# A change to a kernel

A Trainium2 kernel in raw Bass for eight cores. Each change is traced through the code before it is run; then its result is given, and at the end why.

## The inputs

From the reference program:

~~~python
D_MODEL = 1024
BATCH = 2
SEQ = 8192
DEPTH = 1
BLOCK = 128
N_META = 16
N_LEAD = BLOCK
FIRST_VALID = N_LEAD - N_META
HEAD_DIM = 64
BRANCH_WIDTH = D_MODEL // 2
N_BRANCH = 2
SB_HEADS = BRANCH_WIDTH // HEAD_DIM
SW_HEADS = BRANCH_WIDTH // HEAD_DIM
SW_KV_HEADS = 2
SW_GROUP = SW_HEADS // SW_KV_HEADS
SW_KV_WIDTH = SW_KV_HEADS * HEAD_DIM
WINDOW = 128
N_BUCKETS = 32
MAX_DISTANCE = 128
RMS_EPS = 1e-6
SPLIT_SIZES = (
    BRANCH_WIDTH, BRANCH_WIDTH, BRANCH_WIDTH, BRANCH_WIDTH,
    BRANCH_WIDTH, SW_KV_WIDTH, SW_KV_WIDTH, BRANCH_WIDTH,
    N_BRANCH * D_MODEL,
)
PROJ_WIDTH = sum(SPLIT_SIZES)
SPLIT_POINTS = tuple(int(i) for i in np.cumsum(SPLIT_SIZES)[:-1])
def setup_inputs(seed: int = 0) -> dict:
    key = jax.random.key(seed)
    ks = jax.random.split(key, 11)
    f32 = jnp.float32
    x = jax.random.normal(ks[0], (BATCH, SEQ, D_MODEL), f32)
    meta = jax.random.normal(ks[1], (N_META, D_MODEL), f32)
    rel_bias = 0.5 * jax.random.normal(ks[2], (N_BUCKETS, SW_HEADS), f32)
    norm_w = 1.0 + 0.05 * jax.random.normal(ks[3], (DEPTH, D_MODEL), f32)
    w_in = jax.random.normal(ks[4], (DEPTH, D_MODEL, PROJ_WIDTH), f32) * D_MODEL ** -0.5
    q_gain = 1.0 + 0.05 * jax.random.normal(ks[5], (DEPTH, HEAD_DIM), f32)
    k_gain = 1.0 + 0.05 * jax.random.normal(ks[6], (DEPTH, HEAD_DIM), f32)
    sinks = 0.5 * jax.random.normal(ks[7], (DEPTH, SW_HEADS), f32)
    w_branch = jax.random.normal(ks[8], (DEPTH, N_BRANCH, BRANCH_WIDTH, D_MODEL), f32) * BRANCH_WIDTH ** -0.5
    w_out = jax.random.normal(ks[9], (DEPTH, D_MODEL, D_MODEL), f32) * D_MODEL ** -0.5
    return {"x": x, "meta": meta, "rel_bias": rel_bias, "norm_w": norm_w, "w_in": w_in,
            "q_gain": q_gain, "k_gain": k_gain, "sinks": sinks, "w_branch": w_branch,
            "w_out": w_out}
~~~

## The kernel

This version passes the check below. Parts that the changes do not touch are left out, as marked.

~~~python
import contextlib
import numpy as np
import ml_dtypes
import concourse.bass as bass
import concourse.mybir as mybir
from concourse.bass_utils import run_bass_kernel_spmd
F32 = mybir.dt.float32
BF16 = mybir.dt.bfloat16
AF = mybir.ActivationFunctionType
ALU = mybir.AluOpType
D = 1024
SEQ = 8192
LP = SEQ + 128
NBLK = LP // 128
NOWN = 16
TOWN = NOWN * 128
EPS = 1e-6
NEG = -30000.0
# ... lines 19 to 21 left out
def kc_view(t, n):
    return t.rearrange("p (kc c) -> p kc c", kc=n)
def build_program():
    nc = bass.Bass("TRN2", target_bir_lowering=False)
    dt = nc.dram_tensor
    T = Ctx()
    T.hT = dt("hT", [D, LP], F32, kind="ExternalInput").ap()
    T.hTo = dt("hTo", [D, TOWN], F32, kind="ExternalInput").ap()
    T.hTs = dt("hTs", [D, TOWN], F32, kind="ExternalInput").ap()
    T.xo = dt("xo", [TOWN, D], F32, kind="ExternalInput").ap()
    T.w_in = dt("w_in", [D, 5376], F32, kind="ExternalInput").ap()
    T.w_br = dt("w_br", [1024, D], F32, kind="ExternalInput").ap()
    T.w_out = dt("w_out", [D, D], F32, kind="ExternalInput").ap()
    T.nw = dt("nw", [128, 8], F32, kind="ExternalInput").ap()
    T.gains = dt("gains", [128, 2], F32, kind="ExternalInput").ap()
    T.sinkP = dt("sinkP", [128, 4], F32, kind="ExternalInput").ap()
# ... lines 38 to 44 stand in the diff
    T.qt_d = dt("qt_d", [4, 128, TOWN], BF16, kind="Internal").ap()
    T.qh_d = dt("qh_d", [4, 128, TOWN], BF16, kind="Internal").ap()
    T.kh_d = dt("kh_d", [2, 128, 2 * TOWN], BF16, kind="Internal").ap()
    T.vb_d = dt("vb_d", [128, 32 * 128], BF16, kind="Internal").ap()
    T.zas_d = dt("zas_d", [4, 128, TOWN], BF16, kind="Internal").ap()
    T.zbs_d = dt("zbs_d", [4, 128, TOWN], BF16, kind="Internal").ap()
    T.g_d = dt("g_d", [16, 128, TOWN], BF16, kind="Internal").ap()
    T.oa_d = dt("oa_d", [4, 128, TOWN], BF16, kind="Internal").ap()
    T.ob_d = dt("ob_d", [4, 128, TOWN], BF16, kind="Internal").ap()
    with contextlib.ExitStack() as gst, nc.allow_low_precision(reason="bf16 matmul operands by design"):
        T.sem = lambda name: gst.enter_context(nc.semaphore(name))
        phase1(nc, T)
        phase_sb(nc, T)
        phase_swa(nc, T)
        phase4(nc, T)
    return nc
def mm_group(pe, out, pairs):
    n = len(pairs)
    ins = None
    for i, (l, r) in enumerate(pairs):
        ins = pe.matmul(out, lhsT=l, rhs=r, start=(i == 0), stop=(i == n - 1))
    return ins
def phase1(nc, T):
    with contextlib.ExitStack() as st:
        sb = lambda name, shape, dtype: st.enter_context(nc.sbuf_tensor(name, shape, dtype))
        pt = lambda name, shape, dtype: st.enter_context(nc.psum_tensor(name, shape, dtype))
        cb = sb("cb", [128, 1024], BF16)
# ... lines 72 to 79 left out
        R = sb("R", [128, 2, 512], F32)
# ... lines 81 to 101 left out
        ld_cb, ld_nw, ld_gt = T.sem("ld_cb"), T.sem("ld_nw"), T.sem("ld_gt")
        ld_xs = [T.sem("ld_xs%d" % i) for i in range(2)]
        ld_w = [T.sem("ld_w%d" % i) for i in range(2)]
        gq_rdy, eps_rdy = T.sem("gq_rdy"), T.sem("eps_rdy")
        sq_rdy, psr_rdy, rl_rdy, r_rdy, xw_rdy = (T.sem(n) for n in ("sq_rdy", "psr_rdy", "rl_rdy", "r_rdy", "xw_rdy"))
        w_rdy = T.sem("w_rdy")
        grp_rdy, ev_dve, ev_act = T.sem("grp_rdy"), T.sem("ev_dve"), T.sem("ev_act")
        sq2_rdy, psn_rdy, exl_rdy, ex_rdy, nrm_rdy = (T.sem(n) for n in ("sq2_rdy", "psn_rdy", "exl_rdy", "ex_rdy", "nrm_rdy"))
        st_k = [[T.sem("st_k%d%d" % (i, pp)) for pp in range(4)] for i in range(2)]
        st_v = [T.sem("st_v%d" % i) for i in range(2)]
        st_fo = [T.sem("st_fo%d" % i) for i in range(2)]
        st_vb = [T.sem("st_vb%d" % i) for i in range(2)]
# ... lines 114 to 176 left out
        def sync_prog(e):
            def load_x(c):
# ... lines 179 to 183 left out
                e.dma_start(out=prep_view(xs, c), in_=src.rearrange("(kc p) t -> p kc t", p=128)[:, :, t0:t0 + n]).then_inc(ld_xs[pbuf[c]], 16)
            def load_w(i):
                col0, n = wloads[i]
                if i >= 2:
                    e.wait_ge(w_rdy, i - 1)
                e.dma_start(out=kc_view(wst[:, i % 2, 0:8 * n], 8),
                            in_=T.w_in.rearrange("(kc p) c -> p kc c", p=128)[:, :, col0:col0 + n]).then_inc(ld_w[i % 2], 16)
            e.dma_start(out=cb[:], in_=T.cst[:, :]).then_inc(ld_cb, 16)
# ... lines 192 to 204 left out
            for b in range(2):
                e.wait_ge(st_k[b][0], 16 * ((9 if b == 0 else 8) + 8))
                for pp in range(1, 4):
                    e.wait_ge(st_k[b][pp], 16 * (9 if b == 0 else 8))
# ... lines 209 to 211 left out
        def pool_prog(e):
            for ci in range(17):
                src, t0, n = preps[ci]
                b = ci % 2
                for pp in range(4):
                    e.wait_ge(ev_dve, evno[grp[("K", ci, pp)]])
                    e.dma_start(out=T.kt_d[pp, :, t0:t0 + n], in_=kto[:, b, pp * 512:pp * 512 + n]).then_inc(st_k[b][pp], 16)
                nb, blk0 = n // 128, t0 // 128
# ... lines 220 to 229 left out
            for tile in range(2):
                for tq in range(4):
                    for g in range(2):
                        m = nrm[("KB", tile, tq, g)]
                        e.wait_ge(nrm_rdy, m + 1)
                        c0 = tile * TOWN + tq * 512
                        e.dma_start(out=T.kh_d[g, :, c0:c0 + 512], in_=kto[:, m % 2, 0:512]).then_inc(st_k[m % 2][0], 16)
                    vb_b = (tile * 4 + tq) % 2
                    s0 = (tile * 16 + tq * 4) * 128
# ... lines 239 to 306 left out
        def dve_prog(e):
            def norm_x(c):
# ... lines 309 to 313 left out
                if c < 17 and p is not None:
                    nbp = preps[p][2] // 128
                    e.wait_ge(grp_rdy, grp[("V", p, nbp - 1)] + 1)
# ... lines 317 to 320 left out
                ins = None
                for kc in range(8):
                    ins = e.scalar_tensor_tensor(out=xv[:, kc, :], in0=xsv[:, kc, :], scalar=nwt[:, kc:kc + 1], in1=R[:, pbuf[c], 0:n],
                                                 op0=ALU.mult, op1=ALU.mult)
                ins.then_inc(xw_rdy, 1)
            def cast_w(i, dsts):
                n = wloads[i][1]
                e.wait_ge(ld_w[i % 2], 16 * (i // 2 + 1))
                ins = None
                for d in dsts:
                    ins = e.tensor_copy(out=d, in_=kc_view(wst[:, i % 2, 0:8 * n], 8))
                ins.then_inc(w_rdy, 1)
# ... lines 333 to 354 left out
            for ci in range(17):
                n = preps[ci][2]
                for pp in range(4):
                    i = grp[("K", ci, pp)]
                    if ci >= 2:
                        e.wait_ge(st_k[ci % 2][pp], 16 * (ci // 2))
                    e.wait_ge(grp_rdy, i + 1)
                    e.tensor_copy(out=kto[:, ci % 2, pp * 512:pp * 512 + n], in_=ps[:, i % 2, 0:n]).then_inc(ev_dve, 1)
# ... lines 363 to 391 left out
            for tile in range(2):
                for tq in range(4):
                    if tile == 0 and tq + 1 < 4:
                        norm_x(22 + tq)
                    for g in range(2):
# ... lines 397 to 399 left out
                        m0 = m - nrm[("KB", 0, 0, 0)]
                        e.wait_ge(st_k[m % 2][0], 16 * ((9 if m % 2 == 0 else 8) + m0 // 2))
                        if m0 == 0:
                            for b in range(2):
                                for pp in range(1, 4):
                                    e.wait_ge(st_k[b][pp], 16 * (9 if b == 0 else 8))
# ... lines 406 to 413 left out
        def act_prog(e):
            def rms_x(c):
# ... lines 416 to 425 left out
                e.activation(out=Rl[:, 0:n], in_=psr[:, 0:n], func=AF.Ln, bias=epsb[:, 0:1], scale=1.0 / D).then_inc(rl_rdy, 1)
# ... lines 427 to 429 left out
                e.activation(out=R[:, b, 0:n], in_=Rl[:, 0:n], func=AF.Exp, scale=-0.5).then_inc(r_rdy, 1)
            def head_rstd(key):
# ... lines 432 to 442 left out
                e.activation(out=ex[:, b, :], in_=ex[:, b, :], func=AF.Exp, scale=-0.5).then_inc(ex_rdy, 1)
# ... lines 444 to 456 left out
            for fi in range(NF):
                for tq in range(4):
# ... lines 459 to 462 left out
                    elif feats[fi][0] in ("silu", "sig"):
# ... lines 464 to 466 left out
                        e.activation(out=fo[:, fi % 2, tq * 512:(tq + 1) * 512], in_=ps[:, i % 2, :],
                                     func=AF.Sigmoid if feats[fi][0] == "sig" else AF.Silu).then_inc(ev_act, 1)
            rms_x(21)
            for tile in range(2):
                for tq in range(4):
                    if tile == 0 and tq + 1 < 4:
                        rms_x(22 + tq)
                    for g in range(2):
                        head_rstd(("KB", tile, tq, g))
        with nc.Block() as block:
            block.sync(sync_prog)
            block.gpsimd(pool_prog)
            block.tensor(pe_prog)
            block.vector(dve_prog)
            block.scalar(act_prog)
# ... lines 482 to 734 stand in the diff
            block.tensor(pe_prog)
            block.vector(dve_prog)
            block.scalar(act_prog)
def phase_swa(nc, T):
    with contextlib.ExitStack() as st:
        sb = lambda name, shape, dtype: st.enter_context(nc.sbuf_tensor(name, shape, dtype))
        pt = lambda name, shape, dtype: st.enter_context(nc.psum_tensor(name, shape, dtype))
        cb = sb("w_cb", [128, 1024], BF16)
        QH = sb("w_QH", [128, 8, TOWN], BF16)
        KH = sb("w_KH", [128, 2, 2 * TOWN], BF16)
        VB = sb("w_VB", [128, 32 * 128], BF16)
        BM = sb("w_BM", [128, 2, 2048], F32)
        swt = sb("w_swt", [128, 512], F32)
        sk = sb("w_sk", [128, 4], F32)
        esk = sb("w_esk", [128, 4], F32)
# ... lines 750 to 752 left out
        ObT = sb("w_ObT", [128, 4, TOWN], BF16)
        lg = pt("w_lg", [128, 2, 1024], F32)
        OD = pt("w_OD", [128, 2, 512], F32)
        ones64 = cb[:, 384:448]
        units = [(k, g) for k in range(NOWN) for g in range(2)]
        NU = len(units)
        ld_c3, qhz_rdy, ld_qh, ld_kh, ld_vb, ld_sw, ld_sk = (T.sem("w_" + n) for n in ("ld_c3", "qhz_rdy", "ld_qh", "ld_kh", "ld_vb", "ld_sw", "ld_sk"))
        ld_bm = [T.sem("w_ld_bm%d" % i) for i in range(2)]
        esk_rdy, bm_rdy, lg_rdy, lgs_rdy, p_rdy, od_rdy, den_rdy, dnl_rdy, dnr_rdy, ob_rdy, st_ob = (T.sem("w_" + n) for n in (
            "esk_rdy", "bm_rdy", "lg_rdy", "lgs_rdy", "p_rdy", "od_rdy", "den_rdy", "dnl_rdy", "dnr_rdy", "ob_rdy", "st_ob"))
        def sync_prog(e):
            e.dma_start(out=cb[:], in_=T.cst[:, :]).then_inc(ld_c3, 16)
            e.wait_ge(qhz_rdy, 1)
            for pq in range(4):
                for rh in range(2):
                    e.dma_start(out=QH[rh * 64:(rh + 1) * 64, pq * 2 + rh, :], in_=T.qh_d[pq, rh * 64:(rh + 1) * 64, :]).then_inc(ld_qh, 16)
# ... lines 769 to 776 left out
            for pq in range(4):
                e.dma_start(out=T.ob_d[pq], in_=ObT[:, pq, :]).then_inc(st_ob, 16)
            e.wait_ge(st_ob, 16 * 4)
        def pe_prog(e):
            def logits(ui):
# ... lines 782 to 785 left out
                ins = None
                for hl in range(4):
                    h = 4 * g + hl
                    for tile in range(2):
                        ins = e.matmul(lg[:, lb, (hl * 2 + tile) * 128:(hl * 2 + tile + 1) * 128],
                                       lhsT=KH[:, g, tile * TOWN + k * 128:tile * TOWN + (k + 1) * 128],
                                       rhs=QH[:, h, k * 128:(k + 1) * 128], start=True, stop=True)
                ins.then_inc(lg_rdy, 1)
            def values(ui):
                k, g = units[ui]
                lb = ui % 2
                e.wait_ge(p_rdy, ui + 1)
                if ui >= 2:
                    e.wait_ge(ob_rdy, ui - 1)
                ins = None
                for hl in range(4):
                    pql, rh = hl // 2, hl % 2
                    for tile in range(2):
                        slot = tile * 16 + k
                        rhs = P[:, lb, (hl * 2 + tile) * 128:(hl * 2 + tile + 1) * 128]
                        e.matmul(OD[rh * 64:(rh + 1) * 64, lb, pql * 128:(pql + 1) * 128],
                                 lhsT=VB[:, slot * 128 + g * 64:slot * 128 + (g + 1) * 64], rhs=rhs,
                                 start=(tile == 0 and pql == 0), stop=True, tile_position=(0, rh * 64), skip_group_check=True)
                        ins = e.matmul(OD[rh * 64:(rh + 1) * 64, lb, 256 + pql * 128:256 + (pql + 1) * 128], lhsT=ones64, rhs=rhs,
                                       start=False, stop=True, tile_position=(0, rh * 64), skip_group_check=True)
                ins.then_inc(od_rdy, 1)
# ... lines 812 to 821 left out
        def dve_prog(e):
            def add_bias(ui):
# ... lines 824 to 828 left out
                e.tensor_tensor(out=lgs[:, lb, :], in0=lg[:, lb, :], in1=BM[:, 1 if k == 0 else 0, g * 1024:(g + 1) * 1024], op=ALU.add).then_inc(lgs_rdy, 1)
            e.memset(QH[:], 0.0).then_inc(qhz_rdy, 1)
            e.wait_ge(ld_sw, 16)
            for var in range(2):
                e.wait_ge(ld_bm[var], 16)
                ins = None
                for h in range(8):
                    ins = e.tensor_tensor(out=BM[:, var, h * 256:(h + 1) * 256], in0=BM[:, var, h * 256:(h + 1) * 256],
                                          in1=swt[:, var * 256:(var + 1) * 256], op=ALU.add)
                ins.then_inc(bm_rdy, 1)
# ... lines 839 to 841 left out
            for ui in range(NU):
# ... lines 843 to 849 left out
                ins = None
                for pql in range(2):
                    ins = e.tensor_scalar(out=dn[:, lb, pql * 128:(pql + 1) * 128], in0=OD[:, lb, 256 + pql * 128:256 + (pql + 1) * 128],
                                          scalar1=esk[:, 2 * g + pql:2 * g + pql + 1], scalar2=None, op0=ALU.add)
                ins.then_inc(den_rdy, 1)
                e.wait_ge(dnr_rdy, ui + 1)
                for pql in range(2):
                    ins = e.tensor_tensor(out=ObT[:, 2 * g + pql, k * 128:(k + 1) * 128], in0=OD[:, lb, pql * 128:(pql + 1) * 128],
                                          in1=dn[:, lb, pql * 128:(pql + 1) * 128], op=ALU.mult)
                ins.then_inc(ob_rdy, 1)
        def act_prog(e):
            def expo(ui):
# ... lines 862 to 865 left out
                e.activation(out=P[:, lb, :], in_=lgs[:, lb, :], func=AF.Exp).then_inc(p_rdy, 1)
            e.wait_ge(ld_sk, 16)
            e.activation(out=esk[:], in_=sk[:], func=AF.Exp).then_inc(esk_rdy, 1)
            expo(0)
            for ui in range(NU):
# ... lines 871 to 876 left out
                e.activation(out=dn[:, lb, :], in_=dn[:, lb, :], func=AF.Exp, scale=-1.0).then_inc(dnr_rdy, 1)
# ... lines 878 to 882 left out
def phase4(nc, T):
    with contextlib.ExitStack() as st:
        sb = lambda name, shape, dtype: st.enter_context(nc.sbuf_tensor(name, shape, dtype))
        pt = lambda name, shape, dtype: st.enter_context(nc.psum_tensor(name, shape, dtype))
# ... lines 887 to 897 left out
        py = pt("f_py", [128, 4, 512], F32)
# ... lines 899 to 901 left out
        ld_w4 = [T.sem("f_ld_w%d" % i) for i in range(2)]
        w4_rdy, br_rdy, y_rdy, m1_rdy, m2_rdy, mg_rdy, o_rdy, ot_rdy = (T.sem("f_" + n) for n in (
            "w4_rdy", "br_rdy", "y_rdy", "m1_rdy", "m2_rdy", "mg_rdy", "o_rdy", "ot_rdy"))
        ld_oz = [T.sem("f_ld_oz%d" % i) for i in range(2)]
        ld_gg = [T.sem("f_ld_gg%d" % i) for i in range(2)]
        ld_xt = [T.sem("f_ld_xt%d" % i) for i in range(2)]
        st_out = [T.sem("f_st_out%d" % i) for i in range(2)]
# ... lines 909 to 933 left out
        def pool_prog(e):
            for tq in range(4):
# ... lines 936 to 941 left out
                for dc in range(8):
# ... lines 943 to 946 left out
                    e.tensor_tensor(out=mgv[:, dc, :], in0=m1[:, dc % 2, :], in1=m2[:, dc % 2, :], op=ALU.add).then_inc(mg_rdy, 1)
        def pe_prog(e):
            e.wait_ge(w4_rdy, 4)
            for tq in range(4):
                brv, mgv = view(br, tq, 8), view(mg, tq, 8)
                e.wait_ge(br_rdy, tq + 1)
                for dc in range(8):
                    n = 8 * tq + dc
                    for brn in range(2):
                        if n >= 2:
                            e.wait_ge(m1_rdy if brn == 0 else m2_rdy, n - 1)
                        mm_group(e, py[:, (dc % 2) * 2 + brn, :],
                                 [(Wbv[:, brn * 4 + cc, dc * 128:(dc + 1) * 128], brv[:, brn * 4 + cc, :]) for cc in range(4)]).then_inc(y_rdy, 1)
# ... lines 960 to 968 left out
        def dve_prog(e):
# ... lines 970 to 973 left out
            for tq in range(4):
# ... lines 975 to 987 left out
                for tb in range(4):
                    for eh in range(2):
                        n = 8 * tq + tb * 2 + eh
                        e.wait_ge(o_rdy, n + 1)
                        e.tensor_tensor(out=xtv[:, tb, eh * 512:(eh + 1) * 512], in0=po[:, n % 2, :], in1=xtv[:, tb, eh * 512:(eh + 1) * 512], op=ALU.add).then_inc(ot_rdy, 1)
# ... lines 993 to 1010 left out
def host_prep(x, meta, rel_bias, norm_w, w_in, q_gain, k_gain, sinks, w_branch, w_out):
    f32 = np.float32
    x = np.asarray(x, f32)
    B = x.shape[0]
    hTs_b = []
# ... lines 1016 to 1027 left out
    for pq in range(4):
        sinkP[0:64, pq] = sk[2 * pq]
        sinkP[64:128, pq] = sk[2 * pq + 1]
    s_i = np.arange(128)[:, None]
    t_i = np.arange(128)[None, :]
    rel0 = 128 + t_i - s_i
    rel1 = t_i - s_i
    rb = np.asarray(rel_bias, f32)
    biasG = np.zeros((128, 8, 2, 128), f32)
    for h in range(8):
        biasG[:, h, 0, :] = rb[_t5_buckets(rel0), h]
        biasG[:, h, 1, :] = rb[_t5_buckets(rel1), h]
    vis0 = (rel0 < 128)
    vis1 = (rel1 >= 0)
    swm_gen = np.stack([np.where(vis0, 0.0, NEG), np.where(vis1, 0.0, NEG)], axis=1).astype(f32)
    cst = np.zeros((128, 1024), f32)
    jj = np.arange(128)[:, None]
    ss = np.arange(128)[None, :]
    cst[:, 0:128] = np.eye(128)
    cst[:, 128:256] = np.where(jj >= ss, -1.0, 0.0)
    cst[:, 256:384] = np.where(jj < ss, -1.0, 0.0)
    cst[:, 384:512] = 1.0
    cst[:, 512:576] = 1.0
    cst[:, 640 + 64:768] = 1.0
# ... lines 1052 to 1082 stand in the diff
    nc = build_program()
    res = run_bass_kernel_spmd(nc, in_maps, core_ids=list(range(8)))
    B = 2
    outp = np.zeros((B, SEQ, D), np.float32)
    for c in range(8):
        b, j = c // 4, c % 4
        o = np.asarray(res.results[c]["out"], np.float32)
        for k in range(NOWN):
            n = 4 * k + 1 + j
            outp[b, (n - 1) * 128:n * 128] = o[k * 128:(k + 1) * 128]
    return outp
~~~

## The check

Each version is built for the chip and then run in the instruction-level simulator with its race detector on. The run must end, and the outputs must be finite and agree with the reference within bounds. A version can fail by a data race, a semaphore race, a deadlock, NaN or inf, wrong values, a read of memory that it has not written, or a refusal by the build. The simulator fills memory that was never written with NaN and refuses most reads of bytes that still belong to an earlier tile.

## Change 1, to the kernel above

~~~diff
--- before.py
+++ after.py
@@ -38,7 +38,7 @@
     T.biasG = dt("biasG", [128, 2048], F32, kind="ExternalInput").ap()
     T.swm = dt("swm", [128, 512], F32, kind="ExternalInput").ap()
     T.cst = dt("cst", [128, 1024], BF16, kind="ExternalInput").ap()
-    T.sbm = dt("sbm", [128, 9 * 1024], BF16, kind="ExternalInput").ap()
+    T.cst2 = dt("cst2", [128, 512], BF16, kind="ExternalInput").ap()
     T.out = dt("out", [TOWN, D], F32, kind="ExternalOutput").ap()
     T.kt_d = dt("kt_d", [4, 128, LP], BF16, kind="Internal").ap()
     T.v_d = dt("v_d", [128, NBLK * 512], BF16, kind="Internal").ap()
@@ -482,253 +482,305 @@
 def phase_sb(nc, T):
     with contextlib.ExitStack() as st:
         sb = lambda name, shape, dtype: st.enter_context(nc.sbuf_tensor(name, shape, dtype))
-        pt = lambda name, shape, dtype: st.enter_context(nc.psum_tensor(name, shape, dtype))
-        NB = 4
-        NR = 5
-        NZ = 4
+        NBMAX = 25
+        RS = 26
+        NK = 8
+        NV = 3
         cb = sb("b_cb", [128, 1024], BF16)
-        mb = sb("b_mb", [128, 9 * 1024], BF16)
-        KTr = sb("b_KTr", [128, NR, 2 * NB * 128], BF16)
-        Vr = sb("b_Vr", [128, NR, NB * 256], BF16)
-        QT = sb("b_QT", [128, 8, TOWN], BF16)
-        zs = sb("b_zs", [128, NZ, NB * 1024], F32)
-        Lp = sb("b_Lp", [128, 3, NB * 1024], BF16)
-        W = sb("b_W", [128, 3, NB * 1024], BF16)
-        oo = sb("b_oo", [128, 2, 512], BF16)
-        zA = pt("b_zA", [128, 2, 1024], F32)
-        B = pt("b_B", [128, 1024], F32)
-        O2 = pt("b_O", [128, 2, 512], F32)
+        cs2 = sb("b_cs2", [128, 512], BF16)
+        QT = sb("b_QT", [128, 4, TOWN], BF16)
+        KT = sb("b_KT", [128, NK, 4 * 512], BF16)
+        V = sb("b_V", [128, NV, 4 * 512], BF16)
+        LW = sb("b_LW", [128, RS, 2048], BF16)
+        CS = sb("b_CS", [128, NBMAX, 512], BF16)
+        base = sb("b_base", [128, 512], F32)
+        Oacc = sb("b_Oacc", [128, 1024], F32)
+        oo = sb("b_oo", [128, 2, 1024], BF16)
+        warm = sb("b_warm", [128, 2], F32)
+        Z = st.enter_context(nc.psum_tensor("b_Z", [128, 8 * 512], F32))
         ident = cb[:, 0:128]
         negTri = cb[:, 128:256]
-        negRest = cb[:, 256:384]
-        ld_c2, ld_mb, qz_rdy, ld_q = T.sem("ld_c2"), T.sem("ld_mb"), T.sem("qz_rdy"), T.sem("ld_q")
-        ld_k = [T.sem("ld_k%d" % i) for i in range(NR)]
-        ld_v = [T.sem("ld_v%d" % i) for i in range(NR)]
-        z_rdy, zs_rdy, lp_rdy, tri_rdy, rest_rdy, arg_rdy, w_rdy, av_rdy, oo_rdy = (T.sem("b_" + n) for n in (
-            "z_rdy", "zs_rdy", "lp_rdy", "tri_rdy", "rest_rdy", "arg_rdy", "w_rdy", "av_rdy", "oo_rdy"))
-        st_oa = [[T.sem("st_oa%d%d" % (i, c)) for c in range(2)] for i in range(2)]
+        ind = cs2[:, 0:32]
+        negOnes = cs2[:, 128:256]
+        diag2 = cs2[:, 256:512]
+        O = Z[:, 4 * 512:6 * 512]
+        C = Z[:, 6 * 512:7 * 512]
+        ld_c2, ld_q = T.sem("ld_c2"), T.sem("ld_q")
+        ld_k = [T.sem("ld_k%d" % i) for i in range(NK)]
+        ld_v = [T.sem("ld_v%d" % i) for i in range(NV)]
+        za_rdy, lp_rdy, fold_rdy, cs_rdy, base_rdy, arg_rdy, w_rdy, av_rdy, oacc_rdy, oo_rdy = (T.sem("b_" + n) for n in (
+            "za_rdy", "lp_rdy", "fold_rdy", "cs_rdy", "base_rdy", "arg_rdy", "w_rdy", "av_rdy", "oacc_rdy", "oo_rdy"))
+        st_oa = [T.sem("st_oa%d" % i) for i in range(2)]
         steps = []
-        for hf in range(2):
-            for ip in range(8):
-                for kb in range(8 * ip + 8, -1, -1):
-                    act = [1] if kb > 8 * ip + 4 else [0, 1]
-                    kr = kb - (8 * ip + 1)
-                    mt = kr if kr >= 0 else (8 if kb == 0 else None)
-                    first = {c: (kb == (8 * ip + 8 if c == 1 else 8 * ip + 4)) for c in act}
-                    steps.append(dict(hf=hf, ip=ip, kb=kb, act=act, mt=mt, first=first, last=(kb == 0)))
         batches = []
-        for si, stp in enumerate(steps):
-            f0 = steps[batches[-1][0]] if batches else None
-            if batches and len(batches[-1]) < NB and f0["hf"] == stp["hf"] and f0["ip"] == stp["ip"] and f0["act"] == stp["act"]:
-                batches[-1].append(si)
-            else:
-                batches.append([si])
+        for ip in range(8):
+            n = 8 * ip + 9
+            parts = -(-n // NBMAX)
+            sizes = [n // parts + (1 if i < n % parts else 0) for i in range(parts)]
+            kb = n - 1
+            for pi, sz in enumerate(sizes):
+                bt = dict(ip=ip, s0=len(steps), n=sz, first=(pi == 0), last=(pi == parts - 1))
+                for i in range(sz):
+                    steps.append(dict(ip=ip, kb=kb, b=len(batches), i=i, half=(kb > 8 * ip + 4),
+                                      diag=(1 if kb == 8 * ip + 8 else 0 if kb == 8 * ip + 4 else None)))
+                    kb -= 1
+                batches.append(bt)
         nbt = len(batches)
-        place = {}
-        for bi, bt in enumerate(batches):
-            for j, si in enumerate(bt):
-                place[si] = (bi, j)
-        pair = {}
-        for si, stp in enumerate(steps):
-            for c in stp["act"]:
-                pair[(si, c)] = len(pair) + 1
-        pairs_of_batch = [pair[(bt[-1], steps[bt[-1]]["act"][-1])] for bt in batches]
-        unit = [stp["hf"] * 8 + stp["ip"] for stp in steps]
-        def bview(t, slot, bi):
-            bt = batches[bi]
-            lo, hi = (512, 1024) if steps[bt[0]]["act"] == [1] else (0, 1024)
-            return t[:, slot, :].rearrange("p (j c) -> p j c", c=1024)[:, 0:len(bt), lo:hi]
-        def kblock(si):
-            bi, j = place[si]
-            return steps[si]["kb"] - steps[batches[bi][-1]]["kb"]
+        chunks = []
+        for b, bt in enumerate(batches):
+            for i0 in range(0, bt["n"], 4):
+                m = min(4, bt["n"] - i0)
+                s0 = bt["s0"] + i0
+                for s in range(s0, s0 + m):
+                    steps[s]["chunk"] = len(chunks)
+                    steps[s]["j"] = steps[s]["kb"] - steps[s0 + m - 1]["kb"]
+                chunks.append(dict(b=b, s0=s0, m=m, lo=steps[s0 + m - 1]["kb"], end=s0 + m))
+        chunks_of = [[c for c in range(len(chunks)) if chunks[c]["b"] == b] for b in range(nbt)]
+        cs_no, base_no = {}, {}
+        for s, stp in enumerate(steps):
+            if not (stp["i"] == 0 and batches[stp["b"]]["first"]):
+                cs_no[s] = len(cs_no) + 1
+        for b, bt in enumerate(batches):
+            if not bt["last"]:
+                base_no[b] = len(base_no) + 1
+        fold_no = {}
+        for s, stp in enumerate(steps):
+            if stp["kb"] > 0:
+                fold_no[s] = len(fold_no) + 1
+        oacc_no = {}
+        for b, bt in enumerate(batches):
+            if not bt["last"]:
+                oacc_no[b] = len(oacc_no) + 1
+        def cols(t, nb, half):
+            if half:
+                return t.rearrange("p (m c t) -> p m c t", c=2, t=128)[:, :, 1, :]
+            return t
+        def first_pass_bank(x):
+            return Z[:, x * 1024:(x + 1) * 1024]
+        def second_pass_banks(s):
+            h = steps[s]["i"] % 2
+            return Z[:, h * 2048:(h + 1) * 2048]
         vsrc = T.v_d.rearrange("p (blk c) -> p blk c", c=512)
         def sync_prog(e):
-            def load_kv(bi):
-                bt = batches[bi]
-                hf = steps[bt[0]]["hf"]
-                kb_lo, kb_hi = steps[bt[-1]]["kb"], steps[bt[0]]["kb"]
-                nj = kb_hi - kb_lo + 1
-                slot = bi % NR
-                if bi >= NR:
-                    e.wait_ge(av_rdy, batches[bi - NR][-1] + 1)
-                e.dma_start(out=KTr[:, slot, :].rearrange("p (g t) -> p g t", g=2)[:, :, 0:nj * 128],
-                            in_=T.kt_d[2 * hf:2 * hf + 2, :, kb_lo * 128:(kb_hi + 1) * 128].rearrange("g p t -> p g t")).then_inc(ld_k[slot], 16)
-                e.dma_start(out=Vr[:, slot, 0:nj * 256].rearrange("p (j c) -> p j c", c=256),
-                            in_=vsrc[:, kb_lo:kb_hi + 1, hf * 256:(hf + 1) * 256]).then_inc(ld_v[slot], 16)
+            def load_k(c):
+                ch, slot = chunks[c], c % NK
+                if c >= NK:
+                    e.wait_ge(arg_rdy, chunks[c - NK]["end"])
+                e.dma_start(out=KT[:, slot, :].rearrange("p (g t) -> p g t", g=4)[:, :, 0:ch["m"] * 128],
+                            in_=T.kt_d[:, :, ch["lo"] * 128:(ch["lo"] + ch["m"]) * 128].rearrange("g p t -> p g t")).then_inc(ld_k[slot], 16)
+            def load_v(c):
+                ch, slot = chunks[c], c % NV
+                if c >= NV:
+                    e.wait_ge(av_rdy, chunks[c - NV]["end"])
+                e.dma_start(out=V[:, slot, 0:ch["m"] * 512].rearrange("p (j c) -> p j c", c=512),
+                            in_=vsrc[:, ch["lo"]:ch["lo"] + ch["m"], :]).then_inc(ld_v[slot], 16)
             e.dma_start(out=cb[:], in_=T.cst[:, :]).then_inc(ld_c2, 16)
-            for mt in range(3):
-                e.dma_start(out=mb[:, mt * 3072:(mt + 1) * 3072], in_=T.sbm[:, mt * 3072:(mt + 1) * 3072]).then_inc(ld_mb, 16)
-            e.wait_ge(qz_rdy, 1)
+            e.dma_start(out=cs2[:], in_=T.cst2[:, :]).then_inc(ld_c2, 16)
             for g in range(4):
-                for rh in range(2):
-                    e.dma_start(out=QT[rh * 64:(rh + 1) * 64, g * 2 + rh, :], in_=T.qt_d[g, rh * 64:(rh + 1) * 64, :]).then_inc(ld_q, 16)
-            for bi in range(nbt):
-                load_kv(bi)
+                e.dma_start(out=QT[:, g, :], in_=T.qt_d[g, :, :]).then_inc(ld_q, 16)
+            for b in range(nbt + 1):
+                kc = chunks_of[b] if b < nbt else []
+                vc = chunks_of[b - 1] if b >= 1 else []
+                for i in range(max(len(kc), len(vc))):
+                    if i < len(kc):
+                        load_k(kc[i])
+                    if i < len(vc):
+                        load_v(vc[i])
             for ob in range(2):
-                for c in range(2):
-                    e.wait_ge(st_oa[ob][c], 16 * 8)
+                e.wait_ge(st_oa[ob], 16 * 4)
         def pool_prog(e):
-            for hf in range(2):
-                for ip in range(8):
-                    un = hf * 8 + ip
-                    e.wait_ge(oo_rdy, un + 1)
-                    for c in range(2):
-                        k = 2 * ip + c
-                        e.dma_start(out=T.oa_d[2 * hf:2 * hf + 2, :, k * 128:(k + 1) * 128].rearrange("g p t -> p g t"),
-                                    in_=oo[:, un % 2, c * 256:(c + 1) * 256].rearrange("p (g t) -> p g t", g=2)).then_inc(st_oa[un % 2][c], 16)
+            for ip in range(8):
+                e.wait_ge(oo_rdy, ip + 1)
+                e.dma_start(out=T.oa_d[:, :, 2 * ip * 128:(2 * ip + 2) * 128].rearrange("g p t -> p g t"),
+                            in_=oo[:, ip % 2, :].rearrange("p (g t) -> p g t", g=4)).then_inc(st_oa[ip % 2], 16)
         def pe_prog(e):
-            def scores(si):
-                stp = steps[si]
-                zb = si % 2
-                bi, j = place[si]
-                slot, jb = bi % NR, kblock(si)
-                if j == 0:
-                    e.wait_ge(ld_k[slot], 16 * (bi // NR + 1))
-                if si >= 2:
-                    e.wait_ge(zs_rdy, si - 1)
+            def scores(s, z, x):
+                stp = steps[s]
+                slot, j = stp["chunk"] % NK, stp["j"]
+                q0 = 2 * stp["ip"] * 128
                 ins = None
-                for c in stp["act"]:
-                    k = 2 * stp["ip"] + c
-                    for hl in range(4):
-                        pp, rh = hl // 2, hl % 2
-                        qi = (stp["hf"] * 2 + pp) * 2 + rh
-                        ins = e.matmul(zA[:, zb, c * 512 + hl * 128:c * 512 + (hl + 1) * 128],
-                                       lhsT=KTr[:, slot, pp * NB * 128 + jb * 128:pp * NB * 128 + (jb + 1) * 128],
-                                       rhs=QT[:, qi, k * 128:(k + 1) * 128], start=(hl == 0), stop=True, skip_group_check=True)
-                    if stp["mt"] is not None:
-                        m0 = stp["mt"] * 1024 + c * 512
-                        ins = e.matmul(zA[:, zb, c * 512:(c + 1) * 512], lhsT=ident, rhs=mb[:, m0:m0 + 512],
-                                       start=False, stop=True, skip_group_check=True)
-                ins.then_inc(z_rdy, 1)
-            def tri(si, c):
-                bi, j = place[si]
-                if j == 0:
-                    e.wait_ge(lp_rdy, bi + 1)
-                if pair[(si, c)] >= 3 and steps[si]["first"][c]:
-                    e.wait_ge(arg_rdy, pair[(si, c)] - 1)
-                e.matmul(B[:, c * 512:(c + 1) * 512], lhsT=negTri, rhs=Lp[:, bi % 3, j * 1024 + c * 512:j * 1024 + (c + 1) * 512],
-                         start=steps[si]["first"][c], stop=True, skip_group_check=True).then_inc(tri_rdy, 1)
-            def rest(si, c):
-                bi, j = place[si]
-                e.wait_ge(arg_rdy, pair[(si, c)])
-                e.matmul(B[:, c * 512:(c + 1) * 512], lhsT=negRest, rhs=Lp[:, bi % 3, j * 1024 + c * 512:j * 1024 + (c + 1) * 512],
-                         start=False, stop=True, skip_group_check=True).then_inc(rest_rdy, 1)
-            def values(bi):
-                slot = bi % NR
-                e.wait_ge(w_rdy, bi + 1)
-                e.wait_ge(ld_v[slot], 16 * (bi // NR + 1))
-                for si in batches[bi]:
-                    stp = steps[si]
-                    j, jb = place[si][1], kblock(si)
-                    ob = stp["ip"] % 2
-                    if stp["kb"] == 8 * stp["ip"] + 8 and unit[si] >= 2:
-                        e.wait_ge(oo_rdy, unit[si] - 1)
-                    ins = None
-                    for c in stp["act"]:
-                        for hl in range(4):
-                            pp, rh = hl // 2, hl % 2
-                            ins = e.matmul(O2[rh * 64:(rh + 1) * 64, ob, c * 256 + pp * 128:c * 256 + (pp + 1) * 128],
-                                           lhsT=Vr[:, slot, jb * 256 + hl * 64:jb * 256 + (hl + 1) * 64],
-                                           rhs=W[:, bi % 3, j * 1024 + c * 512 + hl * 128:j * 1024 + c * 512 + (hl + 1) * 128],
-                                           start=(c == 1 and stp["first"][1] and pp == 0), stop=True,
-                                           tile_position=(0, rh * 64), skip_group_check=True)
-                    ins.then_inc(av_rdy, 1)
-            e.wait_ge(ld_c2, 16)
-            e.wait_ge(ld_mb, 48)
-            e.wait_ge(ld_q, 16 * 8)
-            for bi in range(2):
-                for si in batches[bi]:
-                    scores(si)
-            done = 0
-            for bi in range(nbt):
-                bt = batches[bi]
-                nxt = list(batches[bi + 2]) if bi + 2 < nbt else []
-                for idx, si in enumerate(bt):
-                    acts = steps[si]["act"]
-                    if idx == 0:
-                        for c in acts:
-                            tri(si, c)
-                    if nxt:
-                        scores(nxt.pop(0))
-                    for c in acts:
-                        rest(si, c)
-                        if idx + 1 < len(bt):
-                            tri(bt[idx + 1], c)
-                for sj in nxt:
-                    scores(sj)
-                if bi % 2 == 0 and bi >= 2:
-                    values(bi - 2)
-                    values(bi - 1)
-                    done = bi
-            for bi in range(done, nbt):
-                values(bi)
+                for pq in range(2):
+                    pp = 2 * x + pq
+                    for rh in range(2):
+                        c0 = (2 * x + rh) * 512 + pq * 256
+                        lo = 128 if stp["half"] else 0
+                        ins = e.matmul(z[:, c0 + lo:c0 + 256], lhsT=KT[rh * 64:(rh + 1) * 64, slot, pp * 512 + j * 128:pp * 512 + (j + 1) * 128],
+                                       rhs=QT[rh * 64:(rh + 1) * 64, pp, q0 + lo:q0 + 256], start=(pq == 0), stop=True, skip_group_check=True)
+                if stp["diag"] is not None:
+                    for rh in range(2):
+                        c0 = (2 * x + rh) * 512
+                        ins = e.matmul(z[:, c0:c0 + 512].rearrange("p (m c t) -> p m c t", c=2, t=128)[:, :, stp["diag"], :], lhsT=ident,
+                                       rhs=diag2.rearrange("p (m t) -> p m t", t=128), start=False, stop=True, skip_group_check=True)
+                return ins
+            def first_pass(s, x):
+                stp = steps[s]
+                if x == 0 and s == chunks[stp["chunk"]]["s0"]:
+                    e.wait_ge(ld_k[stp["chunk"] % NK], 16 * (stp["chunk"] // NK + 1))
+                if stp["i"] == 0:
+                    if x == 0 and s > 0:
+                        e.wait_ge(w_rdy, s)
+                else:
+                    e.wait_ge(lp_rdy, 2 * (s - 1) + x + 1)
+                scores(s, Z[:, 0:2048], x).then_inc(za_rdy, 1)
+            def fold(s):
+                stp = steps[s]
+                e.wait_ge(lp_rdy, 2 * s + 2)
+                if s in cs_no and stp["i"] > 0:
+                    e.wait_ge(cs_rdy, cs_no[s])
+                ins = None
+                for g in range(4):
+                    ins = e.matmul(cols(C[32 * g:32 * g + 32, :], 1, stp["half"]), lhsT=ind,
+                                   rhs=cols(LW[:, s % RS, g * 512:(g + 1) * 512], 1, stp["half"]),
+                                   start=(stp["i"] == 0), stop=True, tile_position=(0, 32 * g), skip_group_check=True)
+                ins.then_inc(fold_rdy, 1)
+            def tri(s, x):
+                stp = steps[s]
+                z = second_pass_banks(s)
+                for g in (2 * x, 2 * x + 1):
+                    ins = e.matmul(cols(z[:, g * 512:(g + 1) * 512], 1, stp["half"]), lhsT=negTri,
+                                   rhs=cols(LW[:, s % RS, g * 512:(g + 1) * 512], 1, stp["half"]), start=False, stop=True, skip_group_check=True)
+                return ins
+            def carry(s):
+                stp = steps[s]
+                z = second_pass_banks(s)
+                part = stp["half"] or (stp["diag"] == 0)
+                e.wait_ge(cs_rdy, cs_no[s])
+                for g in range(4):
+                    ins = e.matmul(cols(z[:, g * 512:(g + 1) * 512], 1, part), lhsT=negOnes[32 * g:32 * g + 32, :],
+                                   rhs=cols(CS[32 * g:32 * g + 32, stp["i"], :], 1, part), start=False, stop=True,
+                                   tile_position=(32 * g, 0), skip_group_check=True)
+                return ins
+            def values(s):
+                stp = steps[s]
+                bt = batches[stp["b"]]
+                slot, j = stp["chunk"] % NV, stp["j"]
+                if stp["i"] == 0:
+                    e.wait_ge(w_rdy, bt["s0"] + bt["n"])
+                if s == chunks[stp["chunk"]]["s0"]:
+                    e.wait_ge(ld_v[slot], 16 * (stp["chunk"] // NV + 1))
+                lo = 128 if stp["half"] else 0
+                for pp in range(4):
+                    for rh in range(2):
+                        c0 = (pp // 2) * 512 + (pp % 2) * 256
+                        w0 = (2 * (pp // 2) + rh) * 512 + (pp % 2) * 256
+                        h = 2 * pp + rh
+                        ins = e.matmul(O[rh * 64:(rh + 1) * 64, c0 + lo:c0 + 256], lhsT=V[:, slot, j * 512 + h * 64:j * 512 + (h + 1) * 64],
+                                       rhs=LW[:, s % RS, w0 + lo:w0 + 256], start=(stp["i"] == 0 and pp % 2 == 0), stop=True,
+                                       tile_position=(0, rh * 64), skip_group_check=True)
+                ins.then_inc(av_rdy, 1)
+            e.wait_ge(ld_c2, 32)
+            e.wait_ge(ld_q, 16 * 4)
+            for b, bt in enumerate(batches):
+                s0, n = bt["s0"], bt["n"]
+                prev = batches[b - 1] if b else None
+                av = 0
+                for i in range(n):
+                    s = s0 + i
+                    first_pass(s, 0)
+                    upto = (prev["n"] * (2 * i + 1)) // (2 * n) if prev else 0
+                    while av < upto:
+                        values(prev["s0"] + av)
+                        av += 1
+                    first_pass(s, 1)
+                    if i > 0:
+                        fold(s - 1)
+                    upto = (prev["n"] * (i + 1)) // n if prev else 0
+                    while av < upto:
+                        values(prev["s0"] + av)
+                        av += 1
+                last = s0 + n - 1
+                for i in range(n):
+                    s = s0 + i
+                    z = second_pass_banks(s)
+                    if i == 0:
+                        e.wait_ge(lp_rdy, 2 * last + 1)
+                    elif i == 1:
+                        if bt["last"]:
+                            e.wait_ge(cs_rdy, cs_no[last])
+                        else:
+                            e.wait_ge(base_rdy, base_no[b])
+                        if b and prev["last"]:
+                            e.wait_ge(oo_rdy, prev["ip"] + 1)
+                        elif b:
+                            e.wait_ge(oacc_rdy, oacc_no[b - 1])
+                    else:
+                        e.wait_ge(w_rdy, s - 1)
+                    scores(s, z, 0)
+                    tri(s, 0)
+                    if i == 0:
+                        e.wait_ge(lp_rdy, 2 * last + 2)
+                        if last in fold_no:
+                            fold(last)
+                    scores(s, z, 1)
+                    ins = tri(s, 1)
+                    if s in cs_no:
+                        ins = carry(s)
+                    ins.then_inc(arg_rdy, 1)
+            for s in range(batches[-1]["s0"], len(steps)):
+                values(s)
         def dve_prog(e):
-            def copy_z(si):
-                bi, j = place[si]
-                lo = 512 if steps[si]["act"] == [1] else 0
-                if bi >= NZ and j == 0:
-                    e.wait_ge(w_rdy, bi - NZ + 1)
-                e.wait_ge(z_rdy, si + 1)
-                e.tensor_copy(out=zs[:, bi % NZ, j * 1024 + lo:(j + 1) * 1024], in_=zA[:, si % 2, lo:1024]).then_inc(zs_rdy, 1)
-            def add_z(si, c):
-                bi, j = place[si]
-                zv = zs[:, bi % NZ, j * 1024 + c * 512:j * 1024 + (c + 1) * 512]
-                e.wait_ge(zs_rdy, si + 1)
-                e.wait_ge(tri_rdy, pair[(si, c)])
-                e.tensor_tensor(out=zv, in0=B[:, c * 512:(c + 1) * 512], in1=zv, op=ALU.add).then_inc(arg_rdy, 1)
-            def out_of(bi):
-                for si in batches[bi]:
-                    if steps[si]["last"]:
-                        un = unit[si]
-                        e.wait_ge(av_rdy, si + 1)
-                        if un >= 2:
-                            for c in range(2):
-                                e.wait_ge(st_oa[un % 2][c], 16 * (un // 2))
-                        e.tensor_copy(out=oo[:, un % 2, :], in_=O2[:, un % 2, :]).then_inc(oo_rdy, 1)
-            e.memset(QT[:], 0.0).then_inc(qz_rdy, 1)
-            for bi in range(2):
-                for si in batches[bi]:
-                    copy_z(si)
-            done = 0
-            for bi in range(nbt):
-                nxt = list(batches[bi + 2]) if bi + 2 < nbt else []
-                for si in batches[bi]:
-                    for c in steps[si]["act"]:
-                        add_z(si, c)
-                    if nxt:
-                        copy_z(nxt.pop(0))
-                for sj in nxt:
-                    copy_z(sj)
-                if bi % 2 == 0 and bi >= 2:
-                    out_of(bi - 2)
-                    out_of(bi - 1)
-                    done = bi
-            for bi in range(done, nbt):
-                out_of(bi)
+            def sums(b):
+                bt = batches[b]
+                s0, n = bt["s0"], bt["n"]
+                if not bt["first"]:
+                    e.wait_ge(arg_rdy, s0)
+                    e.wait_ge(base_rdy, base_no[b - 1])
+                    e.tensor_copy(out=CS[:, 0, :], in_=base[:]).then_inc(cs_rdy, 1)
+                elif b:
+                    e.wait_ge(arg_rdy, s0)
+                for i in range(1, n):
+                    s = s0 + i
+                    part = steps[s]["half"] or steps[s]["diag"] == 0
+                    e.wait_ge(fold_rdy, fold_no[s - 1])
+                    if bt["first"]:
+                        ins = e.tensor_copy(out=cols(CS[:, i, :], 1, part), in_=cols(C, 1, part))
+                    else:
+                        ins = e.tensor_tensor(out=CS[:, i, :], in0=C, in1=base[:], op=ALU.add)
+                    ins.then_inc(cs_rdy, 1)
+                if b:
+                    outputs(b - 1)
+                if not bt["last"]:
+                    e.wait_ge(fold_rdy, fold_no[s0 + n - 1])
+                    if bt["first"]:
+                        e.tensor_copy(out=base[:], in_=C).then_inc(base_rdy, 1)
+                    else:
+                        e.tensor_tensor(out=base[:], in0=C, in1=base[:], op=ALU.add).then_inc(base_rdy, 1)
+            def outputs(b):
+                bt = batches[b]
+                ip = bt["ip"]
+                e.wait_ge(av_rdy, bt["s0"] + bt["n"])
+                if bt["last"] and ip >= 2:
+                    e.wait_ge(st_oa[ip % 2], 16 * (ip // 2))
+                if not bt["first"]:
+                    e.wait_ge(oacc_rdy, oacc_no[b - 1])
+                if bt["first"] and bt["last"]:
+                    e.tensor_copy(out=oo[:, ip % 2, :], in_=O).then_inc(oo_rdy, 1)
+                elif bt["last"]:
+                    e.tensor_tensor(out=oo[:, ip % 2, :], in0=O, in1=Oacc[:], op=ALU.add).then_inc(oo_rdy, 1)
+                elif bt["first"]:
+                    e.tensor_copy(out=Oacc[:], in_=O).then_inc(oacc_rdy, 1)
+                else:
+                    e.tensor_tensor(out=Oacc[:], in0=O, in1=Oacc[:], op=ALU.add).then_inc(oacc_rdy, 1)
+            for b in range(nbt):
+                sums(b)
+            outputs(nbt - 1)
         def act_prog(e):
-            def softplus(bi):
-                e.wait_ge(zs_rdy, batches[bi][-1] + 1)
-                if bi >= 3:
-                    e.wait_ge(rest_rdy, pairs_of_batch[bi - 3])
-                e.activation(out=bview(Lp, bi % 3, bi), in_=bview(zs, bi % NZ, bi), func=AF.Softplus).then_inc(lp_rdy, 1)
-            def weight(bi):
-                e.wait_ge(arg_rdy, pairs_of_batch[bi])
-                if bi >= 3:
-                    e.wait_ge(av_rdy, batches[bi - 3][-1] + 1)
-                e.activation(out=bview(W, bi % 3, bi), in_=bview(zs, bi % NZ, bi), func=AF.Exp).then_inc(w_rdy, 1)
-            softplus(0)
-            lp_next, w_next = 1, 0
-            for bi in range(nbt):
-                if bi % 2 == 0:
-                    while lp_next < nbt and lp_next <= bi + 2:
-                        softplus(lp_next)
-                        lp_next += 1
-                else:
-                    while w_next <= bi:
-                        weight(w_next)
-                        w_next += 1
-            for bi in range(w_next, nbt):
-                weight(bi)
+            e.wait_ge(ld_c2, 32)
+            for b, bt in enumerate(batches):
+                e.activation(out=warm[:, 0:1], in_=cs2[:, 0:1], func=AF.Softplus)
+                for s in range(bt["s0"], bt["s0"] + bt["n"]):
+                    if s >= RS:
+                        e.wait_ge(av_rdy, s - RS + 1)
+                    for x in range(2):
+                        e.wait_ge(za_rdy, 2 * s + x + 1)
+                        half = steps[s]["half"]
+                        e.activation(out=cols(LW[:, s % RS, x * 1024:(x + 1) * 1024], 2, half), in_=cols(first_pass_bank(x), 2, half),
+                                     func=AF.Softplus).then_inc(lp_rdy, 1)
+                e.activation(out=warm[:, 1:2], in_=cs2[:, 0:1], func=AF.Exp)
+                for s in range(bt["s0"], bt["s0"] + bt["n"]):
+                    half = steps[s]["half"]
+                    e.wait_ge(arg_rdy, s + 1)
+                    e.activation(out=cols(LW[:, s % RS, :], 4, half), in_=cols(second_pass_banks(s), 4, half), func=AF.Exp).then_inc(w_rdy, 1)
         with nc.Block() as block:
             block.sync(sync_prog)
             block.gpsimd(pool_prog)
@@ -1052,31 +1104,29 @@
     cst[0:64, 768:832] = 1.0
     cst[64:128, 832:896] = 1.0
     cst_bf = cst.astype(ml_dtypes.bfloat16)
+    cst2 = np.zeros((128, 512), f32)
+    cst2[np.arange(128), np.arange(128) // 4] = 1.0
+    cst2[:, 128:256] = -1.0
+    cst2[:, 256:384] = np.where(s_i < t_i, 0.0, NEG)
+    cst2[:, 384:512] = cst2[:, 256:384]
+    cst2_bf = cst2.astype(ml_dtypes.bfloat16)
     in_maps = []
     for c in range(8):
         b, j = c // 4, c % 4
         own = [4 * k + 1 + j for k in range(NOWN)]
-        hT = hTs_b[b]
-        hTo = np.ascontiguousarray(np.concatenate([hT[:, n * 128:(n + 1) * 128] for n in own], axis=1))
-        hTs = np.ascontiguousarray(np.concatenate([hT[:, (n - 1) * 128:n * 128] for n in own], axis=1))
+        hT = np.zeros((D, LP), f32)
+        hT[:, (3 - j) * 128:] = hTs_b[b][:, 0:LP - (3 - j) * 128]
+        hTo = np.ascontiguousarray(np.concatenate([hT[:, (4 * k + 4) * 128:(4 * k + 5) * 128] for k in range(NOWN)], axis=1))
+        hTs = np.ascontiguousarray(np.concatenate([hT[:, (4 * k + 3) * 128:(4 * k + 4) * 128] for k in range(NOWN)], axis=1))
         xo = np.ascontiguousarray(np.concatenate([x[b, (n - 1) * 128:n * 128] for n in own], axis=0))
         swm = np.zeros((128, 2, 2, 128), f32)
         swm[:, 0] = swm_gen
         swm[:, 1] = swm_gen
         if own[0] == 1:
             swm[0:112, 1, 0, :] = NEG
-        sbm = np.zeros((128, 9, 2, 4, 128), f32)
-        for kr in range(8):
-            for cc in range(2):
-                d = kr - 4 * cc - j
-                if d > 0:
-                    sbm[:, kr, cc] = NEG
-                elif d == 0:
-                    sbm[:, kr, cc] = np.where(s_i < t_i, 0.0, NEG)[:, None, :]
-        sbm[0:112, 8] = NEG
         in_maps.append(dict(hT=hT, hTo=hTo, hTs=hTs, xo=xo, w_in=w_in0, w_br=w_br0, w_out=w_out0, nw=nw, gains=gains,
                             sinkP=sinkP, biasG=biasG.reshape(128, 2048), swm=swm.reshape(128, 512), cst=cst_bf,
-                            sbm=sbm.reshape(128, 9 * 1024).astype(ml_dtypes.bfloat16)))
+                            cst2=cst2_bf))
     return in_maps
 def kernel(x, meta, rel_bias, norm_w, w_in, q_gain, k_gain, sinks, w_branch, w_out):
     in_maps = host_prep(x, meta, rel_bias, norm_w, w_in, q_gain, k_gain, sinks, w_branch, w_out)
~~~

### Trace

1. Hunks in order.
- Inputs: `sbm` becomes `cst2`, [128, 512] bf16.
- `phase_sb` is rewritten. SBUF: `cb, cs2, QT, KT, V, LW, CS, base, Oacc, oo, warm`. PSUM: one tensor `Z` of eight banks, with O = banks 4-5, C = bank 6, first pass banks 0-3, second pass banks 0-3 or 4-7. New semaphores `za_rdy, fold_rdy, cs_rdy, base_rdy, oacc_rdy` and others, and all five programs.
- Host: `cst2` is built, `hT` is shifted per core, `hTo`/`hTs` are cut at new blocks, `sbm` is gone.

2. Space. Bytes per partition: cb 2048, cs2 1024, QT 16384, KT 32768, V 12288, LW 106496, CS 25600, base 2048, Oacc 4096, oo 4096, warm 8. The sum is 206856. The Trainium skill's SBUF page gives about 208 KiB usable, so about 6,000 remain. `Z` is 16384 bytes, exactly all of PSUM, and no other PSUM tensor is opened here.

3. Batches: n = 9, 17, 25, 33, 41, 49, 57, 65 splits into 9; 17; 25; 17,16; 21,20; 25,24; 19,19,19; 22,22,21. The maximum of 25 fits CS. A batch has at most 7 K chunks, so all fit the 8 K slots while both passes use them.

4. Can first-pass bank reuse race? `scores(s, Z[:, 0:2048], x)` writes banks 2x and 2x+1 after `lp_rdy` reaches 2(s-1)+x+1, the softplus that read that half. At i=0 it waits `w_rdy` s, every exp of the earlier batch. ACT reads after `za_rdy` 2s+x+1. Ordered.

5. Second pass. At i=0, banks 0-1 wait for 2*last+1 and banks 2-3 for 2*last+2. At i=1, banks 4-7 include O and C. C's readers are covered by `cs_rdy, cs_no[last]` in a last batch and `base_rdy, base_no[b]` otherwise; O's by `oo_rdy` or `oacc_rdy`. From i=2, `w_rdy` s-1 means the exp of s-2 is done, the same banks. Closed on every branch; at b=0 there is no O yet.

6. Does C lose or corrupt sums? `fold(s)` with `start=(i == 0)` clears bank 6 in each quadrant. In half steps only the c=1 columns are written. Their c=0 bits stay clear, so the first full step (kb = 8ip+4) overwrites. DVE copies only c=1 when `half` or `diag == 0`, so unwritten columns are never read. `fold(s)` waits `cs_no[s]`, and DVE waits `fold_no[s-1]`: strict alternation, with no PE/DVE overlap in the bank.

Numbers for batch 0: cs_no of step 1 is 1, fold_no of step 0 is 1. Step 8 has kb=0 and no fold. Step 9 has fold_no 9. The counts match the increments.

7. Cycle over DVE? `sums(b)` makes CS[1..n-1], then `outputs(b-1)` waits for all values of b-1, which PE issues by the end of the first pass (`upto` = prev n at i=n-1). It then waits for `fold(last)`, issued at second-pass i=0. PE needs `base_rdy` only at i=1. No cycle.

8. LW ring of 26. Softplus of s waits `av_rdy` s-25. For 17 followed by 25, step i needs i-8 old values; before PE demands that softplus it has issued 17(i+1)//25. At i=22: 15 against 14; i=23: 16 against 15; i=24: 17 against 16. For 20 followed by 25 the need is i-5: i=22 gives 18 against 17 and i=23 gives 19 against 18. For 25 followed by 24 the need is i and 25(i+1)//24 is at least i+1. It is tight but satisfied.

9. Sync queue: could K_i stand behind a V load that waits for PE? K_i follows V_{i-1} of the older batch, which needs chunk i-4 consumed. For 17 to 25, K5 and K6 follow V4, which needs 8 values; PE has issued 13 by i=20. For 20 to 25, K5 likewise needs 8, and 16 are issued. K slots wait for arg of chunk c-8, always in an earlier batch. No stall. The per-slot `ld_k` and `ld_v` never have two DMAs in flight.

10. In-place exp. `LW[s % RS]` is overwritten after `arg_rdy` s+1. All folds and tri(s) precede that increment on PE, and matmuls complete in program order (TensorE page). Values read after `w_rdy` for the whole batch. CS is rewritten only after `arg_rdy` s0. `base` is read after `base_rdy`, `Oacc` after `oacc_rdy`. The last reader of `base` is ordered before the rewrite through `cs_rdy` to `fold(last)`. `oo` waits on `st_oa` 16*(ip//2). `warm` is never read.

11. Row tiles. Scores use K rows 0-63 into bank 2x and rows 64-127 into bank 2x+1; carry uses rows 32g into bank g. The PSUM page warns about different row tiles in one bank at once. Bank 1 gets rows 64-127, then full-height tri, then rows 32-63 by carry; scores take 64 rows and carry 32, so the two are not row tiles of one tiling mode. `KT[rh*64...]` and `QT[rh*64...]` start in the same partitions. Partition 96 positions are given explicitly.

12. Accumulation in Z: pq=0 starts and clears the bank, pq=1 overwrites clear bits, and mask, tri and carry add. For diag 0 the carry touches only c=1, right because query block c=0 has no later key. In O, `start` at i=0 with even pp clears the bank for its 64 partitions; odd pp overwrites. Every output column is written, since a first batch has at least 9 steps.

13. Operands: DVE adds have one PSUM input; ACT reads up to four banks in one instruction, which the advanced page allows on trn2. Each matmul stays within one bank with N at most 512. `cst2` is covered by `wait_ge(ld_c2, 32)` on PE and ACT.

14. Algebra. negTri gives minus the sum over jj >= ss; negOnes over 32 rows sums the four-partition groups of `ind`, so the carry is the full sum of later blocks. bf16 CS loses about 2^-9 relative, harmless where exp is not negligible. Head layouts agree: score column (2x+rh)*512+pq*256 equals w0, O column is pp*256, and V column h=2pp+rh.

15. Host shift: own block n=4k+1+j moved by 3-j lies at 4k+4, that is 8ip+4 and 8ip+8, the diag steps. The last is 64, within 65 blocks. Is dropping the `sbm[0:112, 8]` mask safe? Shift padding is zero, so V there is zero provided the projection has no bias; those keys are earliest, so their softplus reaches no valid key. The 112 lead positions need zeros in `hTs_b`, whose lines are left out.

16. Weighing: no fault is found. The riskiest access is the odd second-pass write over C and O, closed by the `base_rdy`/`cs_rdy` and `oo_rdy`/`oacc_rdy` waits at i=1. Remaining doubt lies in builder rules for row tiles and in the unseen padding. The forecast is a pass.

Verdict before the run: it passes the check (chance of passing: 82 in 100).

### Result

The version passed the check. It also gave the right result on a Trainium2 chip.

## Why change 1 passed

A near version failed with a data race:

~~~text
PsumBankConflict: PSUM bank conflict (core 0): PE WRITE(b_Z) and the earlier Activation READ(b_Z) both use PSUM bank 2, partitions 0-31, and nothing orders them: the earlier instruction is Activation instruction #351 and engine PE is only synchronized with Activation instructions through #350.
Prior Instruction I-19368 : ACT Activation out=[dt.bfloat16@b_LW_set+17408:[[53248, 128], [1, 1024]]] in=[dt.float32@b_Z_set+1024:[[4096, 128], [1, 1024]], 0, 1, 0] func=ActivationFunctionType.Softplus  update:S[b_lp_rdy]++1
[cut]
~~~

From that version to this one:

~~~diff
--- before.py
+++ after.py
@@ -708,6 +708,8 @@
                     scores(s, z, 0)
                     tri(s, 0)
-                    if i == 0 and last in fold_no:
-                        fold(last)
+                    if i == 0:
+                        e.wait_ge(lp_rdy, 2 * last + 2)
+                        if last in fold_no:
+                            fold(last)
                     scores(s, z, 1)
                     ins = tri(s, 1)
~~~

The place that broke in the near version is the turn from first to second pass. At `i == 0` the second pass writes banks 0-3, which the first-pass softplus has just read. `e.wait_ge(lp_rdy, 2 * last + 1)` frees only the half read with x=0. The x=1 half needs `e.wait_ge(lp_rdy, 2 * last + 2)` before `scores(s, z, 1)`.

In the near version that second wait was reached only inside `fold(last)`. The call was skipped when `last` was not in `fold_no`, which happens where `kb` is 0: the final batch of each `ip`, eight times in all.

The message fits. The output offset 17408 is 8*2048 + 1024, so slot 8 with x=1, and the input offset 1024 is bank 2. Among the batches' last steps only step 8, with `kb` 0, falls in slot 8. PE is synchronized "through #350", presumably the x=0 softplus, and nothing orders #351 before the write. The PE writer is likely the first matmul of `scores(s, z, 1)`, the first write to bank 2 after the turn; the printed part of the message shows no PE instruction.

The rule comes from the message and the PSUM page: a TensorE write and a ScalarE read on one bank and quadrant must be ordered. The passing code waits unconditionally. No run of the near version on a chip is shown.

The trace in hindsight. Step 5 decided it: "banks 2-3 for 2*last+2" is the ordering that the near version lacked wherever `fold(last)` was skipped. It did not remark that this wait must stand outside `fold`, and step 16 ranked the `i == 1` write over C and O as riskier.

The recount gives 206856 bytes, the same batch sizes, 15 against 14 at i=22 in the LW ring, and 13 values by i=20.

Step 15 rested on left-out lines for the zero lead positions. The pass settles that doubt for these inputs, and settles the builder's acceptance of the row tiles. The separate chip run gave the right result.

To carry over. When a PSUM region changes from one pass's use to the next's, check that the wait for each half's last reader is reached on every path, and not only inside a helper that some batches skip.
